# A change to a kernel

A Trainium2 kernel in raw Bass. Each change is traced through the code before it is run; then its result is given, and at the end why.

## The inputs

From the reference program:

~~~python
D_MODEL = 1024
BATCH = 1
SEQ = 1024
DEPTH = 1
DEC_BATCH = 1
DEC_SEQ = 512
PAST_LEN = 128
D_MIX = D_MODEL
D_RWKV = D_MIX // 2
RWKV_HEAD = 64
RWKV_HEADS = D_RWKV // RWKV_HEAD
D_HGRN = D_MIX - D_RWKV
HGRN_HEAD = 128
HGRN_HEADS = D_HGRN // HGRN_HEAD
DECAY_LORA = 64
AAA_LORA = 64
GATE_LORA = 128
HGRN_CHUNK = 32
N_GROUPS = 4
EXPERTS_PER_GROUP = 8
N_EXPERTS = N_GROUPS * EXPERTS_PER_GROUP
TOP_K_IN_GROUP = 2
D_EXPERT = 512
MOE_BLOCK = 128
NORM_EPS = 1e-6
HGRN_NORM_EPS = 1e-5
LNX_EPS = RWKV_HEAD * 1e-5
C_R = 0
C_K = C_R + D_RWKV
C_V = C_K + D_RWKV
C_WD = C_V + D_RWKV
C_AD = C_WD + 2 * DECAY_LORA
C_GD = C_AD + 2 * AAA_LORA
C_RWKV_END = C_GD + GATE_LORA
C_Q = C_RWKV_END
C_F = C_Q + D_HGRN
C_I = C_F + 2 * D_HGRN
C_G = C_I + D_HGRN
D_IN = C_G + D_HGRN
kernel_name = "hymba_rwkv7_hgrn2_hmoe_encoder"
~~~

The reference program's inputs, by name, type and shape:

~~~text
x_prompt: float32 [1, 1024, 1024]
x_sample: float32 [1, 512, 1024]
norm1_w: float32 [1, 1024]
w_in: float32 [1, 1024, 4480]
mu_shift: float32 [1, 1920]
rwkv_w0: float32 [1, 2, 512]
rwkv_w2: float32 [1, 2, 64, 512]
rwkv_a0: float32 [1, 2, 512]
rwkv_a2: float32 [1, 2, 64, 512]
rwkv_g2: float32 [1, 128, 512]
rwkv_k_k: float32 [1, 512]
rwkv_k_a: float32 [1, 512]
rwkv_r_k: float32 [1, 8, 64]
rwkv_lnx_w: float32 [1, 512]
rwkv_lnx_b: float32 [1, 512]
hgrn_lb: float32 [2, 2, 512]
hgrn_gnorm_w: float32 [1, 128]
w_out: float32 [1, 1024, 1024]
norm2_w: float32 [1, 1024]
router_group_w: float32 [1, 1024, 4]
router_group_b: float32 [1, 4]
router_expert_w: float32 [1, 1024, 32]
router_expert_b: float32 [1, 32]
moe_w_gate: float32 [1, 32, 1024, 512]
moe_w_up: float32 [1, 32, 1024, 512]
moe_w_down: float32 [1, 32, 512, 1024]
final_norm_w: float32 [1024]
~~~

## The kernel

This version passes the check below. Parts that the changes do not touch are left out, as marked.

~~~python
from contextlib import ExitStack
import numpy as np
import concourse.bass as bass
from concourse import mybir
F32 = mybir.dt.float32
I32 = mybir.dt.int32
U32 = mybir.dt.uint32
ALU = mybir.AluOpType
ACT = mybir.ActivationFunctionType
AX_X = mybir.AxisListType.X
P = 128
D = 1024
KT = D // P
SEQ_P, SEQ_S = 1024, 512
T = SEQ_P + SEQ_S
SPAN = 512
SPANS = T // SPAN
TILES = T // P
CH = 32
# ... lines 20 to 23 left out
CW = SPAN // CH
# ... lines 25 to 29 left out
NG, EG, NE, DE = 4, 8, 32, 512
KD = DE // P
NBLK = 2 * T // P + NE - 1
NBLK += NBLK % 2
NUNIT = 4 * P
# ... lines 35 to 37 left out
COLS = [(h, q) for h in range(PAIRS) for q in range(4)] + [(h, 4) for h in range(GATED, PAIRS)]
# ... lines 39 to 48 left out
    last = SEQ_P // CH - 1
    return last - c if c <= last else last + CHUNKS - c
WAY = (slice(None), slice(None, None, -1))
class Marks:
    def __init__(self, sem, names, base=0):
        self.sem, self.names, self.base, self.k = sem, names.split(), base, 0
    def inc(self, name):
        assert self.names[self.k] == name, (self.names[self.k], name)
        self.k = (self.k + 1) % len(self.names)
        return self.sem, 1
    def ago(self, name, step, back):
        return None if isinstance(step, int) and step < back else self.at(name, step - back)
    def at(self, name, step):
        return self.sem, step * len(self.names) + (self.base + self.names.index(name) + 1)
class Bank:
    def __init__(self, made, read):
        self.made, self.read, self.use = made, read, {}
# ... lines 66 to 73 left out
class Kernel:
# ... lines 75 to 78 left out
    def sem(self, name):
        handle = self.nc.alloc_semaphore(name)
        self.spent.append(handle)
        return handle
    def dram(self, name, shape, dt=F32):
        return self.nc.dram_tensor(name, shape, dt, kind="Internal").ap()
    def build(self):
        nc = self.nc
        with self.ctx:
            self.keep = self.ctx
            sb = lambda n, s, dt=F32: self.ctx.enter_context(nc.sbuf_tensor(n, s, dt))
            self.ident = sb("ident", [P, P])
            self.headsum = sb("headsum", [P, P])
            self.allsum = sb("allsum", [P, P])
            self.pool_turn = self.nc.alloc_semaphore("pool_turn")
# ... lines 94 to 106 left out
            self.total = self.dram("total", (T + P, D))
            self.constants()
            with ExitStack() as hctx:
                self.hT = hctx.enter_context(nc.sbuf_tensor("hT", [P, KT, T], F32))
                with ExitStack() as wctx:
                    self.r_wcol = [wctx.enter_context(nc.sbuf_tensor(f"r_wcol{q}", [P, KT, P], F32)) for q in range(3)]
# ... lines 113 to 121 left out
            self.dest = [sb(f"dest{k}", [P, TILES], U32) for k in range(2)]
            self.expert = sb("expert", [P, NBLK], I32)
            self.unit = sb("unit", [P, NBLK + 4], I32)
            self.rounds = sb("rounds", [P, 1], I32)
            self.routing_tiles(sb)
            self.y = sb("y", [P, 2 * PAIRS, T])
            weight = lambda n, s: sb("e_" + n, s)
            self.wg, self.wu, self.wd = [weight("wg0", [P, KT, DE])], [weight("wu0", [P, KT, DE])], [weight("wd0", [P, KD, D])]
            self.wg.append(weight("wg1", [P, KT, DE]))
            self.wg_loaded, self.wu_loaded, self.wd_loaded = ([self.sem(f"e_{n}_loaded{u}") for u in range(2)]
                                                              for n in ("wg", "wu", "wd"))
# ... lines 133 to 145 stand in the diff
                    self.route()
                if self.upto >= 8:
                    self.experts()
            if self.upto >= 9:
                self.combine()
# ... lines 151 to 157 left out
    def waits(self, eng, *waits):
        for w in waits:
            if w is not None:
                eng.wait_ge(*w)
    def hold_sp(self, sp, *waits):
        self.waits(sp, *waits)
    def hold_pe(self, pe, *waits):
        self.waits(pe, *waits)
    def store_tokens(self, eng, dst, src, s, cols, sem):
        t0 = s * SPAN
        tiles = src[:].rearrange("p (i n) -> p i n", n=P)
        eng.dma_start(dst[0, t0:t0 + SPAN, cols].rearrange("(i p) n -> p i n", p=P), tiles).then_inc(sem, 16)
        by_step = dst[1, :, cols].rearrange("(c k) n -> k c n", k=CH)
        for q in range(P // CH):
            first = step_of(s * CW + q)
            rows = by_step[:, first - (CW - P // CH):first + 1:P // CH][:, ::-1]
            eng.dma_start(rows, tiles[q * CH:(q + 1) * CH]).then_inc(sem, 16)
    def constants(self):
        nc = self.nc
        made = self.sem("const_made")
        with nc.Block() as block:
            @block.gpsimd
            def _(pool):
                nc.gpsimd.memset(self.ident[:], 0.0).then_inc(made, 1)
                nc.gpsimd.memset(self.headsum[:], 1.0).then_inc(made, 1)
                nc.gpsimd.memset(self.allsum[:], 1.0).then_inc(made, 1)
                pool.wait_ge(made, 3)
                nc.gpsimd.affine_select(out=self.ident[:], in_=self.ident[:], compare_op=ALU.not_equal, fill=1.0,
                                        base=0, pattern=[[-1, P]], channel_multiplier=1).then_inc(made, 1)
                nc.gpsimd.affine_select(out=self.headsum[:, 0:RH], in_=self.headsum[:, 0:RH], compare_op=ALU.is_gt,
                                        fill=0.0, base=RH, pattern=[[0, RH]], channel_multiplier=-1).then_inc(made, 1)
                nc.gpsimd.affine_select(out=self.headsum[:, RH:], in_=self.headsum[:, RH:], compare_op=ALU.is_ge,
                                        fill=0.0, base=-RH, pattern=[[0, RH]], channel_multiplier=1).then_inc(made, 1)
                pool.wait_ge(made, 6)
    def norm_in(self):
        nc = self.nc
        RING = 4
        with ExitStack() as ctx:
# ... lines 196 to 201 left out
            x_loaded = [self.sem(f"n_x_loaded{u}") for u in range(RING)]
            w_loaded = self.sem("n_w_loaded")
            act_q = Marks(self.sem("n_act_squares"), "squares")
            act_r = Marks(self.sem("n_act_scaled"), "root scaled")
# ... lines 206 to 209 left out
            src = lambda t: self.a["x_prompt"][0, t * P:(t + 1) * P] if t * P < SEQ_P else \
                self.a["x_sample"][0, t * P - SEQ_P:(t + 1) * P - SEQ_P]
            with nc.Block() as block:
                @block.sync
                def _(sp):
                    def load(t):
                        self.waits(sp, act_r.ago("scaled", t, RING))
                        sp.dma_start(x[t % RING][:], src(t)).then_inc(x_loaded[t % RING], 16)
# ... lines 218 to 270 left out
    def project_rwkv(self):
# ... lines 272 to 274 left out
        at = [s * SPAN if s < SEQ_P // SPAN else s * SPAN + 2 for s in range(SPANS)]
        W = T + 2
        with ExitStack() as ctx:
            sb = lambda n, s, dt=F32: ctx.enter_context(nc.sbuf_tensor(n, s, dt))
            psum = lambda n: ctx.enter_context(nc.psum_tensor(n, [P, SPAN], F32))
# ... lines 280 to 326 left out
            AHEAD = 2
# ... lines 328 to 332 left out
            with nc.Block() as block:
                @block.sync
                def _(sp):
# ... lines 336 to 351 left out
                    def load_gate(h):
                        c = C_G + h * P
                        self.hold_sp(sp, pe_proj.at(f"p{3 * h + 2}", PAIRS))
                        sp.dma_start(wcol[h][:], a["w_in"][0, :, c:c + P].rearrange("(k p) n -> p k n", p=P)
                                     ).then_inc(w_loaded[h], 16)
# ... lines 357 to 419 left out
                def _(eng):
# ... lines 421 to 488 left out
                    def first():
# ... lines 490 to 510 left out
                def _(eng):
# ... lines 512 to 519 left out
                    def norm_sq(v):
                        if v < NORMS:
                            j, s = divmod(v, SPANS)
                            self.waits(eng, dve_mix.at("mixed0", j + 1), pe_norm.ago("turned", v, 1))
                            nc.scalar.activation(ksq[:], mixed[(j + 1) % 2][0][:, at[s]:at[s] + SPAN], ACT.Square,
                                                 scale=k_k[:, j:j + 1]).then_inc(*act_norm.inc("sq"))
# ... lines 526 to 735 left out
    def mix_rwkv_project_hgrn(self, spent):
# ... lines 737 to 740 left out
        RING = 4
# ... lines 742 to 746 left out
        with ExitStack() as ctx:
            sb = lambda n, s, dt=F32: ctx.enter_context(nc.sbuf_tensor(n, s, dt))
            psum = lambda n, s: ctx.enter_context(nc.psum_tensor("m_ps_" + n, s, F32))
# ... lines 750 to 816 left out
            def place(k, s, turned=False):
                first = SPANS * sum(2 if q == 1 else 1 for _, q in COLS[:k])
# ... lines 819 to 835 left out
            with nc.Block() as block:
# ... lines 837 to 1052 left out
                def _(eng):
# ... lines 1054 to 1065 left out
                    def unit(k, s, turned):
                        h, q = COLS[k]
                        self.waits(eng, pe_h.at("unit", place(k, s, turned)))
                        src = pp[(SPANS * k + s) % 2][:]
# ... lines 1070 to 1084 left out
                    def logs(m):
                        h, d = m // 2, m % 2
                        for s in range(SPANS):
                            self.waits(eng, dve_k.at(f"k{s}", m))
                            nc.scalar.activation(fl[m % 2][:, span(s)], fl[m % 2][:, span(s)], ACT.Ln,
                                                 scale=olb[:, d, h:h + 1], bias=lb[:, d, h:h + 1]
# ... lines 1091 to 1144 left out
                def _(eng):
# ... lines 1146 to 1203 left out
                    def scaled(m, s):
                        d, u = m % 2, (3 * m + s) % 2
                        self.waits(eng, act_e.at(f"ek{s}", m))
                        nc.vector.tensor_tensor(kqst[u][:, 1, WAY[d]], split(qs[:, span(s)]), kqst[u][:, 1, WAY[d]], ALU.mult
                                                ).then_inc(*dve_q.inc(f"Q{s}"))
                        nc.vector.tensor_tensor(kqst[u][:, 0, WAY[d]], split(kf[m % 2][:, span(s)]), kqst[u][:, 0, WAY[d]],
                                                ALU.mult).then_inc(*dve_q.inc(f"K{s}"))
# ... lines 1211 to 1264 left out
    def routing_tiles(self, sb):
        NT = 2
# ... lines 1267 to 1271 left out
        self.token = [sb(f"q_token{k}", [P, TILES, 3], U32) for k in range(2)]
        self.gate = [token[:, :, 2].bitcast(F32) for token in self.token]
# ... lines 1274 to 1282 left out
        self.before = [sb(f"q_before{u}", [P, NT, NE]) for u in range(2)]
# ... lines 1284 to 1292 left out
    def choose(self, eng, g, part):
# ... lines 1294 to 1298 left out
        wide = lambda ap, n: ap.unsqueeze(2).broadcast_to((P, NT, n))
# ... lines 1300 to 1349 left out
            v.tensor_tensor(b[:, 1], b[:, 0], self.picked[:, 0], ALU.add).then_inc(*dve.inc("second"))
# ... lines 1351 to 1357 left out
    def rank(self, eng, g, ps):
        ps = ps[:, 0:2 * NE]
# ... lines 1360 to 1373 left out
        v.tensor_scalar(self.inv[:], self.e2[:], 1.0, None, ALU.add).then_inc(*dve.inc("add"))
# ... lines 1375 to 1400 left out
    def mix_hgrn_project_out(self):
# ... lines 1402 to 1410 left out
        RING_B, RING_G, RING_X = 2, 2, 3
        with ExitStack() as ctx:
            sb = lambda n, s, dt=F32: ctx.enter_context(nc.sbuf_tensor(n, s, dt))
            psum = lambda n, s: ctx.enter_context(nc.psum_tensor("o_ps_" + n, s, F32))
# ... lines 1415 to 1435 left out
            sq, wide = ([sb(f"o_{n}{u}", [P, SPAN]) for u in range(2)] for n in ("sq", "wide"))
# ... lines 1437 to 1449 left out
            ps_y = psum("y", [P, SPAN])
# ... lines 1451 to 1464 left out
            x_loaded = [self.sem(f"o_x_loaded{u}") for u in range(RING_X)]
# ... lines 1466 to 1476 left out
            dve_x = Marks(self.sem("o_dve_x1"), "x1")
# ... lines 1478 to 1487 left out
            src = lambda t: a["x_prompt"][0, t * P:(t + 1) * P] if t * P < SEQ_P else \
# ... lines 1489 to 1495 left out
            def fillers():
# ... lines 1497 to 1506 left out
                def late(name, n, cost, *more):
                    if 0 <= n < TILES:
                        out.append((name, (n,) + more, cost, 0))
# ... lines 1510 to 1589 left out
            schedule(turn_k=lambda c, d: bank_k.claim(("t", c, d)), grow=lambda c, d: bank_k.claim(("kv", c, d)),
                     out=lambda c, d: bank_o.claim(("o", c, d)), r_mean=lambda k: bank_x.claim(("mean", k)),
                     n_wide=lambda k: bank_x.claim(("wide", k)), turn=lambda n, h: bank_x.claim(("turn", n, h)),
                     n_ss=lambda k: bank_y.claim(("ss", k)), routed=lambda n: bank_y.claim(("logits", n)),
                     rank=lambda g: bank_y.claim(("rank", g)))
            with nc.Block() as block:
                @block.gpsimd
                def _(pool):
                    nc.gpsimd.memset(mask[:], 1.0).then_inc(filled, 1)
                    pool.wait_ge(filled, 1)
                    for q in range(NC):
                        r = slice(q * CH, (q + 1) * CH)
                        for d, sign in ((0, 1), (1, -1)):
                            m = mask[r, d, r]
                            nc.gpsimd.affine_select(out=m, in_=m, compare_op=ALU.is_ge, fill=0.0,
                                                    base=0, pattern=[[sign, CH]], channel_multiplier=-sign
                                                    ).then_inc(filled, 1)
                            if q:
                                nc.gpsimd.memset(mask[r, d, 0:q * CH], 0.0).then_inc(filled, 1)
# ... lines 1609 to 1615 stand in the diff
                    nc.gpsimd.iota(self.count_i[:], [[1, NE]], base=0, channel_multiplier=0)
                    nc.gpsimd.memset(self.strict[:], 1.0).then_inc(filled, 1)
                    pool.wait_ge(filled, FILLED + 1)
                    nc.gpsimd.affine_select(out=self.strict[:], in_=self.strict[:], compare_op=ALU.is_gt, fill=0.0, base=0,
                                            pattern=[[1, P]], channel_multiplier=-1).then_inc(*self.index.inc("made"))
# ... lines 1621 to 1627 left out
                def _(sp):
# ... lines 1629 to 1660 left out
                    def load_x(n):
                        if n < TILES:
                            u = n % RING_X
                            if n >= RING_X:
                                self.waits(sp, bank_x.full(("turn", n - RING_X, 1)), (h2_stored[u], n // RING_X * 16))
                            sp.dma_start(work[u][:], src(FINISHED[n])).then_inc(x_loaded[u], 16)
                    def store_h2(n):
                        self.waits(sp, dve_t.at("h2", n))
                        t = FINISHED[n]
                        sp.dma_start(self.h2[t * P:(t + 1) * P], work[n % RING_X][:]).then_inc(h2_stored[n % RING_X], 16)
                    def x1(n):
                        t = FINISHED[n]
                        self.waits(sp, dve_x.at("x1", n))
                        for r in (t, TILES) if n == 0 else (t,):
                            sp.dma_start(self.total[r * P:(r + 1) * P].rearrange("p (k n) -> p k n", k=KY), self.x1_of(t)
# ... lines 1676 to 1682 stand in the diff
                            load_kq(c + 2)
                    def out(c, d):
                        if d and c + 2 < TILES:
                            load_v(c + 2)
                    sp.dma_start(decay[:], self.hdecay.rearrange("d j p c -> p (d j) c")).then_inc(decay_loaded, 16)
# ... lines 1688 to 1692 left out
                    with nc.allow_non_contiguous_dma(reason="small weights"):
                        load_g(0)
                        for dst, w in ((lnw[:], a["rwkv_lnx_w"][0].rearrange("(t p) -> p t", p=P)),
                                       (lnb[:], a["rwkv_lnx_b"][0].rearrange("(t p) -> p t", p=P)),
                                       (gn[:], a["hgrn_gnorm_w"][0].rearrange("(p o) -> p o", o=1))):
                            sp.dma_start(dst, w).then_inc(scales_loaded, 16)
                        load_g(1)
                        load_v(1)
                    def r_mean(k):
# ... lines 1702 to 1704 left out
                        elif k == KY:
                            self.waits(sp, self.index.at("unused", 0))
                            rows = self.slots.rearrange("(p k) o -> p k o", p=P)
                            for q in range(NUNIT // P):
                                sp.dma_start(rows[:, q * P:(q + 1) * P], self.unused[:]).then_inc(self.cleared, 16)
                        elif k == KY + 1:
                            with nc.allow_non_contiguous_dma(reason="small weights"):
                                for dst, w in ((n2w[:], a["norm2_w"].partition_broadcast(P)),
# ... lines 1713 to 1716 left out
                                    sp.dma_start(dst, w).then_inc(params, 16)
# ... lines 1718 to 1720 left out
                    schedule(scores=scores, out=out, scanned=scanned, x1=x1, r_mean=r_mean, n_wide=lambda k: load_g(k + RING_G),
                             turn=lambda n, h: load_x(n + RING_X) if h else store_h2(n))
# ... lines 1723 to 1726 left out
                def _(eng):
# ... lines 1728 to 1745 left out
                    def turn_k(c, d):
# ... lines 1747 to 1749 left out
                        last.then_inc(bank_k.made, 1)
# ... lines 1751 to 1784 left out
                    def half(n, h, part):
# ... lines 1786 to 1794 left out
                    def turn(n, h):
                        self.waits(eng, dve_t.at("h2", n), bank_x.free(("turn", n, h)))
                        for i in range(PAIRS):
                            c = h * PAIRS + i
                            last = nc.tensor.transpose(ps_x[:, i * P:(i + 1) * P], work[n % RING_X][:, c * P:(c + 1) * P],
                                                       self.ident[:])
                        last.then_inc(bank_x.made, 1)
# ... lines 1802 to 1810 left out
                    schedule(scores=scores, turn_k=turn_k, grow=grow, out=out, r_mean=r_mean, n_ss=n_ss, n_wide=n_wide,
                             half=half, turn=turn, routed=routed, rank=rank)
                @block.scalar
                def _(eng):
# ... lines 1815 to 1817 left out
                    def out(c, d):
                        t, second = goes_to(c, d)
# ... lines 1820 to 1855 left out
                    def turn(n, h):
                        self.waits(eng, bank_x.full(("turn", n, h)), bank_y.full(("logits", n - 1)))
                        nc.scalar.activation(h2T[:, h * SPAN:(h + 1) * SPAN], ps_x[:], ACT.Copy).then_inc(bank_x.read, 1)
# ... lines 1859 to 1861 left out
                def _(eng):
# ... lines 1863 to 1926 left out
                    def out(c, d):
                        t, second = goes_to(c, d)
# ... lines 1929 to 1951 left out
                    def n_wide(k):
                        u = k % RING_G
                        self.waits(eng, bank_x.full(("wide", k)), (scales_loaded, 16 * 3))
                        if is_r(k):
# ... lines 1956 to 1959 left out
                            self.waits(eng, bank_x.done(("wide", k)), (g_loaded[u], 32 * (k // RING_G + 1)))
# ... lines 1961 to 1964 left out
                        else:
# ... lines 1966 to 1968 left out
                            self.waits(eng, bank_x.done(("wide", k)),
                                       (g_loaded[u], 32 * ITEMS // RING_G + 16 * ((k - ITEMS) // RING_G + 1)))
                            nc.vector.tensor_tensor(rows, rows, by_k(gt[u][:]), ALU.mult).then_inc(*dve_h.inc("gated"))
                    def x1(n):
                        u = n % RING_X
                        self.waits(eng, pe_out.at("out", n), (x_loaded[u], (n // RING_X + 1) * 16))
                        nc.vector.tensor_tensor(self.x1_of(FINISHED[n]), by_k(ps_out[:]), by_k(work[u][:]), ALU.add
                                                ).then_inc(*dve_x.inc("x1"))
# ... lines 1977 to 1980 left out
                    def h2n(n):
# ... lines 1982 to 1984 left out
                        nc.vector.scalar_tensor_tensor(by_k(work[n % RING_X][:]), self.x1_of(FINISHED[n]), rq[:, n:n + 1],
                                                       by_k(n2w[:]), ALU.mult, ALU.mult).then_inc(*dve_t.inc("h2"))
# ... lines 1987 to 1998 left out
    def route(self):
# ... lines 2000 to 2002 left out
        with ExitStack() as ctx:
            sb = lambda n, s, dt=F32: ctx.enter_context(nc.sbuf_tensor("q_" + n, s, dt))
            part_i, even_i, limit_i = sb("part_i", [P, 1], I32), sb("even_i", [P, NBLK // 2], I32), sb("limit_i", [P, NJ], I32)
            part, even, limit = sb("part", [P, 1]), sb("even", [P, NBLK // 2]), sb("limit", [P, NJ])
            ones = sb("ones", [P, NE])
            over = sb("over", [P, NE, NJ])
            nb, end, past, skip = (sb(n, [P, NE]) for n in ("nb", "end", "past", "skip"))
            which, begun_at, unit_f, rounds_f = (sb(n, [P, 1]) for n in ("which", "begun_at", "unit_f", "rounds_f"))
            begun = sb("begun", [P, NBLK // 2])
            table = sb("table", [P, 2, CH])
            ps_rank = ctx.enter_context(nc.psum_tensor("q_ps_rank", [P, 2 * P], F32))
            ps_count = ctx.enter_context(nc.psum_tensor("q_ps_count", [P, NE], F32))
            ps_table = ctx.enter_context(nc.psum_tensor("q_ps_table", [P, 2 * P], F32))
            pool = Marks(self.sem("q_pool"), "limits")
            dve = Marks(self.sem("q_plan"), "part even limit ones over nb nb1 end past which skip begun_at unit unit1 last "
                        "table0 table1 expert unit_i "
                        "begun rounds_f rounds")
            pos = Marks(self.sem("q_pos"), "pos")
            pe = Marks(self.sem("q_pe_plan"), "rank count table")
# ... lines 2022 to 2048 stand in the diff
                @block.tensor
                def _(eng):
                    self.rank(eng, G, ps_rank).then_inc(*pe.inc("rank"))
                    self.waits(eng, self.dve_q.at("carry", G))
                    nc.tensor.matmul(ps_count[:], self.allsum[:], self.before[1 - G % 2][:, 0], start=True, stop=True
                                     ).then_inc(*pe.inc("count"))
                    self.waits(eng, dve.at("table1", 0))
                    for n in range(2):
                        last = nc.tensor.matmul(ps_table[0:CH, n * P:(n + 1) * P], table[:, n], self.ident[:], start=True,
# ... lines 2058 to 2060 left out
                def _(eng):
# ... lines 2062 to 2074 left out
                    v.tensor_tensor(over[:], ps_count[:].unsqueeze(2).broadcast_to((P, NE, NJ)),
                                    limit[:].unsqueeze(1).broadcast_to((P, NE, NJ)), ALU.is_gt).then_inc(*dve.inc("over"))
# ... lines 2077 to 2089 left out
                    v.scalar_tensor_tensor(unit_f[:], which[:], float(T // P), part[:], ALU.mult, ALU.add
                                           ).then_inc(*dve.inc("unit"))
                    after("unit")
                    v.tensor_tensor(unit_f[:], unit_f[:], begun_at[:], ALU.subtract).then_inc(*dve.inc("unit1"))
                    v.tensor_scalar(which[:], which[:], float(NE - 1), None, ALU.min).then_inc(*dve.inc("last"))
# ... lines 2095 to 2097 left out
                    self.waits(eng, pe.at("table", 0))
                    v.tensor_copy(self.expert[0:CH], ps_table[0:CH, 0:NBLK]).then_inc(*dve.inc("expert"))
                    v.tensor_copy(self.unit[0:CH], ps_table[0:CH, P:P + NBLK + 4]).then_inc(*dve.inc("unit_i"))
                    v.tensor_scalar(begun[:], even[:], end[:, NE - 1:NE], None, ALU.is_lt).then_inc(*dve.inc("begun"))
                    after("begun")
# ... lines 2103 to 2128 stand in the diff
            sb = lambda n, s, dt=F32: ctx.enter_context(nc.sbuf_tensor("e_" + n, s, dt))
            psum = lambda n, w: ctx.enter_context(nc.psum_tensor("e_ps_" + n, [P, w], F32))
            wg, wu, wd = self.wg, self.wu, self.wd
            slots, x = self.e_slots, self.e_x
            row = [sb(f"row{u}", [P, 2], U32) for u in range(2)]
# ... lines 2134 to 2249 stand in the diff
        with ExitStack() as ctx:
            sb = lambda n, s, dt=F32: ctx.enter_context(nc.sbuf_tensor("c_" + n, s, dt))
            AHEAD = 6
            x = [sb(f"x{u}", [P, D]) for u in range(AHEAD)]
            out, junk = ([sb(f"{n}{u}", [P, D]) for u in range(2)] for n in ("out", "junk"))
            fw = sb("fw", [P, D])
            ss, rq = sb("ss", [P, TILES]), sb("rq", [P, TILES])
            fw_loaded = self.sem("c_fw_loaded")
            x_loaded = [self.sem(f"c_x_loaded{u}") for u in range(AHEAD)]
            stored = [self.sem(f"c_stored{u}") for u in range(2)]
            act = Marks(self.sem("c_act"), "sq root")
            dve_n = Marks(self.sem("c_dve_normed"), "meansq inv out")
            with nc.Block() as block:
# ... lines 2263 to 2270 stand in the diff
                    sp.dma_start(fw[:], self.a["final_norm_w"].partition_broadcast(P)).then_inc(fw_loaded, 16)
                    def load(t):
                        u = t % AHEAD
                        self.waits(sp, dve_n.ago("out", t, AHEAD))
                        sp.dma_start(x[u][:], self.total[t * P:(t + 1) * P]).then_inc(x_loaded[u], 16)
# ... lines 2276 to 2287 left out
                def _(eng):
                    for t in range(TILES):
                        u = t % 2
                        self.waits(eng, (x_loaded[t % AHEAD], (t // AHEAD + 1) * 16), act.ago("sq", t, 2))
# ... lines 2292 to 2329 left out
~~~

## The check

Each version is built for the chip and then run in the instruction-level simulator with its race detector on. The run must end, and the outputs must be finite and agree with the reference within bounds. A version can fail by a data race, a semaphore race, a deadlock, NaN or inf, wrong values, a read of memory that it has not written, or a refusal by the build. The simulator fills memory that was never written with NaN and refuses most reads of bytes that still belong to an earlier tile.

## Change 1, to the kernel above

~~~diff
--- before.py
+++ after.py
@@ -133,13 +133,19 @@
             if self.upto >= 5:
                 self.mix_hgrn_project_out()
             self.e_slots = sb("e_slots", [P, NBLK + 4, 3], U32)
-            self.e_idx = [sb(f"e_idx{u}", [P, 1], U32) for u in range(2)]
+            self.e_tok = sb("e_tok", [P, NBLK + 4, 12], U32)
+            self.e_quarter = sb("e_quarter", [P, 4], U32)
+            self.e_row = sb("e_row", [P, 4], U32)
+            self.e_idx = [sb(f"e_idx{u}", [P, 4], U32) for u in range(2)]
             self.e_x_loaded = [self.sem(f"e_x_loaded{u}") for u in range(2)]
             self.e_slots_loaded = self.sem("e_slots_loaded")
             self.e_first_loaded = self.sem("e_first_loaded")
+            self.e_tok_loaded = self.sem("e_tok_loaded")
+            self.e_quarters = self.sem("e_quarters")
+            self.e_row_made = self.sem("e_tokens_taken")
             self.e_idx_made = self.sem("e_idx_made")
             with ExitStack() as ectx:
-                self.e_x = [sb(f"e_x{u}", [P, D]) for u in range(2)]
+                self.e_x = [sb(f"e_x{u}", [P, 4, D // 4]) for u in range(2)]
                 self.wu.append(ectx.enter_context(nc.sbuf_tensor("e_wu1", [P, KT, DE], F32)))
                 self.wd.append(ectx.enter_context(nc.sbuf_tensor("e_wd1", [P, KD, D], F32)))
                 if self.upto >= 7:
@@ -1609,7 +1615,7 @@
                     pool.wait_ge(filled, FILLED)
                     nc.gpsimd.iota(self.unused[:, :, 1], [[1, P]], base=T, channel_multiplier=0)
                     for k in range(2):
-                        nc.gpsimd.iota(self.token[k][:, :, 0], [[P, TILES]], base=0, channel_multiplier=1)
+                        nc.gpsimd.iota(self.token[k][:, :, 0], [[4 * P, TILES]], base=0, channel_multiplier=4)
                         nc.gpsimd.iota(self.token[k][:, :, 1], [[P, TILES]], base=0, channel_multiplier=1)
                     nc.gpsimd.memset(self.unused[:, :, 2], 0)
                     nc.gpsimd.memset(self.unused[:, :, 0], 0).then_inc(*self.index.inc("unused"))
@@ -1676,7 +1682,8 @@
                                          ).then_inc(total_stored, 16)
                     def scanned():
                         self.waits(sp, bank_o.full(("o", TILES - 1, 1)), bank_k.done(("kv", TILES - 1, 1)))
-                        self.load_gate_up(sp, 0, 0)
+                        self.load_gate(sp, 0, 0)
+                        self.load_up(sp, 0, 0)
                         self.load_down(sp, 0, 0)
                     def scores(c):
                         if c + 2 < TILES:
@@ -2022,27 +2029,31 @@
             with nc.Block() as block:
                 @block.sync
                 def _(sp):
-                    self.waits(sp, (self.e_x_loaded[0], 16), dve.at("expert", 0))
+                    self.waits(sp, (self.e_x_loaded[0], 64), dve.at("expert", 0))
                     second = sp.value_load(self.expert[0:1, 1:2], min_val=0, max_val=NE - 1)
-                    self.load_gate_up(sp, second, 1)
-                    self.load_down(sp, second, 1)
+                    self.load_gate(sp, second, 1)
+                    self.load_up(sp, second, 1)
                 @block.gpsimd
                 def _(eng):
+                    for q in range(4):
+                        nc.gpsimd.memset(self.e_quarter[CH * q:CH * q + CH], q).then_inc(self.e_quarters, 1)
+                    self.waits(eng, (self.e_quarters, 4))
                     nc.gpsimd.iota(part_i[:], [[0, 1]], base=0, channel_multiplier=1)
                     nc.gpsimd.iota(even_i[:], [[2, NBLK // 2]], base=0, channel_multiplier=0)
                     nc.gpsimd.iota(limit_i[:], [[P, NJ]], base=P, channel_multiplier=0).then_inc(*pool.inc("limits"))
                     self.scatter(eng, G)
                     eng.wait_ge(self.scattered, 2 * TILES * 16)
                     with nc.allow_non_contiguous_dma(reason="pairs of indices"):
-                        eng.dma_start(self.e_slots[:, 0:1], self.by_unit()[0:1].rearrange("o p k -> p o k")
-                                      ).then_inc(self.e_first_loaded, 16)
+                        self.load_tokens(eng, slice(0, 1), 0, self.e_first_loaded)
                         self.waits(eng, dve.at("unit_i", 0))
                         for b in range(1, 4):
-                            self.load_slots(eng, slice(b, b + 1))
+                            self.load_tokens(eng, slice(b, b + 1), self.unit_of(eng, slice(b, b + 1)), self.e_tok_loaded)
                         self.waits(eng, (self.e_first_loaded, 16))
                         self.gather(eng, 0, 0, slice(0, 1))
-                        self.waits(eng, (self.e_slots_loaded, 48))
+                        self.waits(eng, (self.e_tok_loaded, 48))
                         self.gather(eng, 1, 1, slice(1, 2))
+                        for b in range(4):
+                            self.load_slots(eng, slice(b, b + 1), self.unit_of(eng, slice(b, b + 1)))
                 @block.scalar
                 def _(eng):
                     self.weigh(eng, G)
@@ -2103,26 +2114,39 @@
                     v.tensor_reduce(rounds_f[:], begun[:], AX_X, ALU.add).then_inc(*dve.inc("rounds_f"))
                     after("rounds_f")
                     v.tensor_copy(self.rounds[:], rounds_f[:]).then_inc(*dve.inc("rounds"))
-    def load_gate_up(self, sp, e, u):
-        for dst, name, loaded in ((self.wg, "moe_w_gate", self.wg_loaded), (self.wu, "moe_w_up", self.wu_loaded)):
-            src = self.a[name][0].rearrange("e (p c) n -> (e p) c n", c=KT)[bass.ds(e * P, P)]
-            sp.dma_start(dst[u][:], src).then_inc(loaded[u], 16)
+    def load_gate(self, sp, e, u):
+        src = self.a["moe_w_gate"][0].rearrange("e (p c) n -> (e p) c n", c=KT)[bass.ds(e * P, P)]
+        sp.dma_start(self.wg[u][:], src).then_inc(self.wg_loaded[u], 16)
+    def load_up(self, sp, e, u):
+        src = self.a["moe_w_up"][0].rearrange("e (p c) n -> (e p) c n", c=KT)[bass.ds(e * P, P)]
+        sp.dma_start(self.wu[u][:], src).then_inc(self.wu_loaded[u], 16)
     def load_down(self, sp, e, u):
         src = self.a["moe_w_down"][0].rearrange("e (c p) n -> p (e c) n", p=P)[:, bass.ds(e * KD, KD)]
         sp.dma_start(self.wd[u][:], src).then_inc(self.wd_loaded[u], 16)
     def by_unit(self):
         return self.slots.rearrange("(b p) o -> b p o", p=P)
-    def load_slots(self, eng, b):
-        at = eng.value_load(self.unit[0:1, b], min_val=0, max_val=NUNIT - 1)
-        eng.dma_start(self.e_slots[:, b], self.by_unit()[bass.ds(at, 1)].rearrange("o p k -> p o k")
+    def unit_of(self, eng, b):
+        return eng.value_load(self.unit[0:1, b], min_val=0, max_val=NUNIT - 1)
+    def load_slots(self, eng, b, unit):
+        src = self.slots.rearrange("(b j g) k -> b g j k", j=CH, g=4)[bass.ds(unit, 1)]
+        eng.dma_start(self.e_slots[:, b], src.rearrange("o g j k -> g (o j) k")
                       ).then_inc(self.e_slots_loaded, 16)
+    def load_tokens(self, eng, b, unit, loaded):
+        src = self.slots.rearrange("(b j g) k -> b j (g k)", j=CH, g=4)[bass.ds(unit, 1)]
+        eng.dma_start(self.e_tok[:, b], src.broadcast_to((4, CH, 12))
+                      ).then_inc(loaded, 16)
     def gather(self, eng, b, u, at):
-        self.nc.gpsimd.tensor_copy(self.e_idx[u][:], self.e_slots[:, at, 0]).then_inc(self.e_idx_made, 1)
+        self.nc.gpsimd.tensor_copy(self.e_row[:].unsqueeze(1), self.e_tok[:, at, 0:12:3]).then_inc(self.e_row_made, 1)
+        self.waits(eng, (self.e_row_made, b + 1))
+        eng.sem_inc(self.pool_turn, 1)
+        self.nc.gpsimd.tensor_tensor(self.e_idx[u][:], self.e_row[:], self.e_quarter[:], ALU.add).then_inc(self.e_idx_made, 1)
         self.waits(eng, (self.e_idx_made, b + 1))
-        eng.sem_inc(self.pool_turn, 1)
-        self.nc.gpsimd.indirect_dma_start(
-            self.e_x[u][:], None, self.h2, bass.IndirectOffsetOnAxis(ap=self.e_idx[u][:, 0:1], axis=0)
-        ).then_inc(self.e_x_loaded[u], 16)
+        for g in range(4):
+            eng.sem_inc(self.pool_turn, 1)
+            self.nc.gpsimd.indirect_dma_start(
+                self.e_x[u][:, g], None, self.h2.rearrange("t (q e) -> (t q) e", q=4),
+                bass.IndirectOffsetOnAxis(ap=self.e_idx[u][:, g:g + 1], axis=0)
+            ).then_inc(self.e_x_loaded[u], 16)
     def experts(self):
         nc = self.nc
         with ExitStack() as ctx:
@@ -2134,116 +2158,144 @@
             gate = [r[:, 1:2].bitcast(F32) for r in row]
             xT, y = ([sb(f"{n}{u}", [P, D]) for u in range(2)] for n in ("xT", "y"))
             silu, hid = sb("silu", [P, DE]), [sb(f"hid{u}", [P, DE]) for u in range(2)]
-            ps_g, ps_u, ps_t, ps_y = psum("g", DE), psum("u", DE), psum("t", D), psum("y", D)
-            slots_loaded = self.e_slots_loaded
-            row_made = self.sem("e_row_made")
+            ps_g, ps_u, ps_y = psum("g", DE), psum("u", DE), psum("y", D)
+            slots_loaded, tok_loaded = self.e_slots_loaded, self.e_tok_loaded
+            row_made = self.sem("e_place_made")
             y_free = self.sem("e_y_free")
             x_loaded = self.e_x_loaded
             y_stored = self.sem("e_y_stored")
-            pe_x = Marks(self.sem("e_pe_x"), "turned")
-            pe = Marks(self.sem("e_pe"), "gate up down", base=6)
-            act_x = Marks(self.sem("e_act_x"), "turned")
+            pe = Marks(self.sem("e_pe"), "gate late up", base=6)
             act = Marks(self.sem("e_act"), "silu y", base=2)
-            dve = Marks(self.sem("e_dve"), "hid y", base=2)
+            dve = Marks(self.sem("e_dve"), "y hid", base=2)
             dve_x = Marks(self.sem("e_dve_x"), "turned")
-            def blocks(eng, body):
+            down = lambda b: pe.at("late", b + 1)
+            y_act, y_dve = (lambda b: act.at("y", b + 1)), (lambda b: dve.at("y", b + 1))
+            def blocks(eng, body, last):
+                body(0, 0, 0)
+                body(1, 1, 0)
                 rounds = eng.value_load(self.rounds[0:1, 0:1], min_val=1, max_val=NBLK // 2)
-                with eng.Fori(0, rounds) as half:
+                with eng.Fori(1, rounds) as half:
                     for u in range(2):
                         body(half * 2 + u, u, half)
-                return rounds
+                last(rounds * 2, rounds)
             with nc.Block() as block:
                 @block.sync
                 def _(sp):
+                    expert = lambda b: sp.value_load(self.expert[0:1, bass.ds(b, 1)], min_val=0, max_val=NE - 1)
                     rounds = sp.value_load(self.rounds[0:1, 0:1], min_val=1, max_val=NBLK // 2)
+                    before = expert(1)
+                    self.load_down(sp, before, 1)
                     with sp.Fori(1, rounds) as half:
-                        for u in range(2):
-                            b = half * 2 + u
-                            e = sp.value_load(self.expert[0:1, bass.ds(b, 1)], min_val=0, max_val=NE - 1)
-                            self.hold_sp(sp, pe.at("up", b - 2))
-                            self.load_gate_up(sp, e, u)
-                            self.hold_sp(sp, pe.at("down", b - 2))
-                            self.load_down(sp, e, u)
+                        first, second = expert(half * 2), expert(half * 2 + 1)
+                        self.hold_sp(sp, pe.at("gate", half * 2 - 2))
+                        self.load_gate(sp, first, 0)
+                        self.hold_sp(sp, pe.at("up", half * 2 - 2))
+                        self.load_up(sp, first, 0)
+                        self.hold_sp(sp, pe.at("gate", half * 2 - 1))
+                        self.load_gate(sp, second, 1)
+                        self.hold_sp(sp, down(half * 2 - 2))
+                        self.load_down(sp, first, 0)
+                        self.hold_sp(sp, pe.at("up", half * 2 - 1))
+                        self.load_up(sp, second, 1)
+                        self.hold_sp(sp, down(half * 2 - 1))
+                        self.load_down(sp, second, 1)
                 @block.gpsimd
                 def _(eng):
                     with nc.allow_non_contiguous_dma(reason="pairs of indices"):
                         eng.sem_inc(y_free, 2)
-                        self.waits(eng, pe_x.at("turned", 0))
+                        self.waits(eng, dve_x.at("turned", 0))
                         self.gather(eng, 2, 0, slice(2, 3))
                         def body(b, u, half):
+                            self.waits(eng, dve_x.at("turned", b + 1), (tok_loaded, b * 16 + 48))
+                            eng.sem_inc(self.pool_turn, 1)
+                            self.gather(eng, b + 3, 1 - u, bass.ds(b + 3, 1))
+                            unit = self.unit_of(eng, bass.ds(b + 4, 1))
+                            self.load_tokens(eng, bass.ds(b + 4, 1), unit, tok_loaded)
+                            self.load_slots(eng, bass.ds(b + 4, 1), unit)
+                            self.waits(eng, (slots_loaded, b * 16 + 64))
+                            eng.sem_inc(self.pool_turn, 1)
                             nc.gpsimd.tensor_copy(row[u][:].unsqueeze(1), slots[:, bass.ds(b, 1), 1:3]).then_inc(row_made, 1)
-                            self.waits(eng, (row_made, b + 1), act.at("y", b), dve.at("y", b))
+                            self.waits(eng, (row_made, b + 1), y_act(b), y_dve(b))
                             eng.sem_inc(self.pool_turn, 1)
                             nc.gpsimd.indirect_dma_start(
                                 self.total, bass.IndirectOffsetOnAxis(ap=row[u][:, 0:1], axis=0), y[u][:], None,
                                 compute_op=ALU.add
                             ).then_inc(y_stored, 16)
-                            self.waits(eng, pe_x.at("turned", b + 1), (slots_loaded, b * 16 + 48))
-                            eng.sem_inc(self.pool_turn, 1)
-                            self.gather(eng, b + 3, 1 - u, bass.ds(b + 3, 1))
-                            self.load_slots(eng, bass.ds(b + 4, 1))
                             self.waits(eng, (y_stored, b * 16 + 16))
                             eng.sem_inc(y_free, 1)
-                        blocks(eng, body)
+                        blocks(eng, body, lambda n, rounds: None)
                 @block.tensor
                 def _(eng):
                     eng.sem_inc(pe.sem, 6)
-                    def turn(b, u, half):
-                        self.hold_pe(eng, (x_loaded[u], half * 16 + 16),
-                                     None if isinstance(b, int) else act_x.at("turned", b - 1),
-                                     None if isinstance(b, int) else dve_x.at("turned", b - 1))
-                        for c in range(KT):
-                            last = nc.tensor.transpose(ps_t[:, c * P:(c + 1) * P], x[u][:, c:D:KT], self.ident[:])
-                        last.then_inc(*pe_x.inc("turned"))
-                    turn(0, 0, 0)
-                    def body(b, u, half):
-                        self.hold_pe(eng, act_x.at("turned", b), dve_x.at("turned", b))
-                        for name, w, ps, loaded in (("gate", wg, ps_g, self.wg_loaded), ("up", wu, ps_u, self.wu_loaded)):
-                            self.hold_pe(eng, (loaded[u], half * 16 + 16))
-                            for q in range(KD):
-                                for c in range(KT):
-                                    last = nc.tensor.matmul(ps[:, q * P:(q + 1) * P], w[u][:, c, q * P:(q + 1) * P],
-                                                            xT[u][:, c * P:(c + 1) * P], start=c == 0,
-                                                            stop=c == KT - 1)
-                            last.then_inc(*pe.inc(name))
-                        turn(b + 1, 1 - u, half + u)
-                        self.hold_pe(eng, dve.at("hid", b), act.at("y", b - 1), dve.at("y", b - 1),
-                                     (self.wd_loaded[u], half * 16 + 16))
+                    def wide(b, u, half, name):
+                        w, ps, loaded = {"gate": (wg, ps_g, self.wg_loaded), "up": (wu, ps_u, self.wu_loaded)}[name]
+                        self.hold_pe(eng, (loaded[u], half * 16 + 16))
+                        for q in range(KD):
+                            for c in range(KT):
+                                last = nc.tensor.matmul(ps[:, q * P:(q + 1) * P], w[u][:, c, q * P:(q + 1) * P],
+                                                        xT[u][:, c * P:(c + 1) * P], start=c == 0, stop=c == KT - 1)
+                        return last
+                    def late(b, u, half):
+                        self.hold_pe(eng, dve.at("hid", b), y_act(b - 1), y_dve(b - 1), (self.wd_loaded[u], half * 16 + 16))
                         for n in range(2):
                             for q in range(KD):
                                 last = nc.tensor.matmul(ps_y[:, n * 512:(n + 1) * 512], hid[u][:, q * P:(q + 1) * P],
                                                         wd[u][:, q, n * 512:(n + 1) * 512],
                                                         start=q == 0, stop=q == KD - 1)
-                        last.then_inc(*pe.inc("down"))
-                    blocks(eng, body)
+                        return last
+                    def body(b, u, half):
+                        self.hold_pe(eng, dve_x.at("turned", b), act.at("silu", b - 1))
+                        gate = wide(b, u, half, "gate")
+                        if isinstance(b, int) and b == 0:
+                            gate.then_inc(pe.sem, 2)
+                            pe.inc("gate"), pe.inc("late")
+                        else:
+                            gate.then_inc(*pe.inc("gate"))
+                            late(b - 1, 1 - u, half + u - 1).then_inc(*pe.inc("late"))
+                        self.hold_pe(eng, dve.at("hid", b - 1))
+                        wide(b, u, half, "up").then_inc(*pe.inc("up"))
+                    def last(n, rounds):
+                        late(n - 1, 1, rounds - 1).then_inc(pe.sem, 2)
+                    blocks(eng, body, last)
                 @block.scalar
                 def _(eng):
                     eng.sem_inc(act.sem, 2)
-                    def turn(b, u):
-                        self.waits(eng, pe_x.at("turned", b), pe.at("up", b - 2))
-                        nc.scalar.activation(xT[u][:, 0:512], ps_t[:, 0:512], ACT.Copy).then_inc(*act_x.inc("turned"))
-                    turn(0, 0)
+                    def scaled(b, u):
+                        self.waits(eng, down(b), (y_free, b + 1), (row_made, b + 1))
+                        return nc.scalar.activation(y[u][:, 0:512], ps_y[:, 0:512], ACT.Copy, scale=gate[u])
                     def body(b, u, half):
                         self.waits(eng, pe.at("gate", b), dve.at("hid", b - 1))
-                        nc.scalar.activation(silu[:], ps_g[:], ACT.Silu).then_inc(*act.inc("silu"))
-                        turn(b + 1, 1 - u)
-                        self.waits(eng, pe.at("down", b), (y_free, b + 1), (row_made, b + 1))
-                        nc.scalar.activation(y[u][:, 0:512], ps_y[:, 0:512], ACT.Copy, scale=gate[u]).then_inc(*act.inc("y"))
-                    blocks(eng, body)
+                        made = nc.scalar.activation(silu[:], ps_g[:], ACT.Silu)
+                        if isinstance(b, int) and b == 0:
+                            made.then_inc(act.sem, 2)
+                            act.inc("silu"), act.inc("y")
+                        else:
+                            made.then_inc(*act.inc("silu"))
+                            scaled(b - 1, 1 - u).then_inc(*act.inc("y"))
+                    blocks(eng, body, lambda n, rounds: scaled(n - 1, 1).then_inc(act.sem, 2))
                 @block.vector
                 def _(eng):
                     eng.sem_inc(dve.sem, 2)
-                    def turn(b, u):
-                        self.waits(eng, pe_x.at("turned", b), pe.at("up", b - 2))
-                        nc.vector.tensor_copy(xT[u][:, 512:], ps_t[:, 512:]).then_inc(*dve_x.inc("turned"))
-                    turn(0, 0)
+                    def turn(b, u, half):
+                        self.waits(eng, (x_loaded[u], half * 64 + 64), pe.at("up", b - 2))
+                        nc.vector.transpose(xT[u][:].rearrange("p (c g j) -> p g c j", g=4, j=CH),
+                                            x[u][:].rearrange("p g (i c) -> p g c i", c=KT)).then_inc(*dve_x.inc("turned"))
+                    turn(0, 0, 0)
+                    def scaled(b, u):
+                        self.waits(eng, down(b), (y_free, b + 1), (row_made, b + 1))
+                        return nc.vector.tensor_scalar(y[u][:, 512:], ps_y[:, 512:], gate[u], None, ALU.mult)
                     def body(b, u, half):
-                        self.waits(eng, pe.at("up", b), act.at("silu", b), pe.at("down", b - 2))
-                        nc.vector.tensor_tensor(hid[u][:], ps_u[:], silu[:], ALU.mult).then_inc(*dve.inc("hid"))
-                        turn(b + 1, 1 - u)
-                        self.waits(eng, pe.at("down", b), (y_free, b + 1), (row_made, b + 1))
-                        nc.vector.tensor_scalar(y[u][:, 512:], ps_y[:, 512:], gate[u], None, ALU.mult).then_inc(*dve.inc("y"))
-                    blocks(eng, body)
+                        turn(b + 1, 1 - u, half + u)
+                        if not (isinstance(b, int) and b == 0):
+                            scaled(b - 1, 1 - u).then_inc(*dve.inc("y"))
+                        self.waits(eng, pe.at("up", b), act.at("silu", b), down(b - 2))
+                        made = nc.vector.tensor_tensor(hid[u][:], ps_u[:], silu[:], ALU.mult)
+                        if isinstance(b, int) and b == 0:
+                            made.then_inc(dve.sem, 2)
+                            dve.inc("y"), dve.inc("hid")
+                        else:
+                            made.then_inc(*dve.inc("hid"))
+                    blocks(eng, body, lambda n, rounds: scaled(n - 1, 1).then_inc(dve.sem, 1))
     def combine(self):
         nc = self.nc
         EPS = 1e-6
@@ -2263,8 +2315,8 @@
                 @block.gpsimd
                 def _(eng):
                     rounds = eng.value_load(self.rounds[0:1, 0:1], min_val=1, max_val=NBLK // 2)
-                    self.waits(eng, (self.e_x_loaded[0], rounds * 16 + 32), (self.e_x_loaded[1], rounds * 16 + 16),
-                               (self.e_slots_loaded, rounds * 32 + 48))
+                    self.waits(eng, (self.e_x_loaded[0], rounds * 64 + 128), (self.e_x_loaded[1], rounds * 64 + 64),
+                               (self.e_slots_loaded, rounds * 32 + 64), (self.e_tok_loaded, rounds * 32 + 48))
                     eng.sem_inc(self.pool_turn, 1)
                 @block.sync
                 def _(sp):
~~~

### Trace

1. The diff, hunk by hunk.
- Setup: adds `e_tok` [P,60,12], `e_quarter`, `e_row`, four-wide `e_idx`, three semaphores; `e_x` becomes [P,4,256].
- Iota: `token[...,0]` becomes 4·token.
- `scanned`: gate and up loads are split.
- `route`: waits for 64 on `e_x_loaded[0]`, drops the second down load, fills `e_quarter`, loads tokens, gathers twice, then issues four `load_slots`.
- Helpers: new slot layout; `gather` issues four indirect DMAs.
- `experts`: blocks 0 and 1 are peeled, the down product runs one block late, `ps_t` goes, the turn moves to a vector 32×32 transpose.
- `combine`: new final counts.

2. Do indices and layout still meet? `e_tok` partition 32q+j holds the triples of slots 4j..4j+3, and `0:12:3` takes their 4·token. `e_quarter` adds q. The largest row is 4·1535+3 = 6143, inside the 6144 quarter rows. Then `e_x[32q+j,g,8i+c]` is feature 256q+8i+c of slot 4j+g. The transpose puts it on partition 32q+i, column 128c+32g+j. That is feature 8p+c, as the weights' `(p c)` wants, and output row 32g+j. `load_slots` puts slot 4j+g on partition 32g+j. The layouts agree.

3. Are the new operands legal and written first? The transpose has three free dims of 4, 8, 32 and 32-wide blocks, SBUF to SBUF, as the Trainium skill's vector page describes. `e_quarter` is memset in four 32-partition parts and waited at 4. `e_row` copies 12:3, four values, after its load is waited: `e_first_loaded` 16 for block 0, `e_tok_loaded` 48 for blocks 1..3. The DMA destinations [128,1,12] and [128,1,3] match 4·32·12 and 4·32·3 elements. Nothing printed forbids the differing split.

4. PE marks: base 6, three names. Block 0's gate adds 2, giving 8 = `late` step 0; up gives 9. Block 1: gate 10, late(0) 11 = `down(0)`, up 12. A middle block, 10: gate 37, late(9) 38 = `down(9)`, up 39. The end adds 2 to 6+3n, giving 3n+8 = `down(n-1)`. ACT: block 0 reaches 4, silu(1) 5, y(0) 6; the end gives 2n+4 = `y_act(n-1)`. DVE: block 0 reaches 4, y(0) 5, hid(1) 6; the end gives 2n+3 = `y_dve(n-1)`. The counts agree.

5. Can the new order deadlock? PE block b needs turned(b), made in DVE body b-1 before that body's other work. Late(b-1) needs hid(b-1) and y(b-2), both from bodies b-1. DVE body b turns b+1 after up(b-1), scales b-1 after late(b-1), then waits up(b), which follows late(b-1) on PE. Pool body b waits turned(b+1), whose gather was body b-2 or the prologue, and issues gather b+3 before waiting for y(b). SP waits in PE order: gate, up, next gate, down, up, down; down(2h-1) follows gate(2h), whose weight is already being loaded. No cycle.

6. Buffer reuse. `xT[u]` waits up(b-2). `hid[u]` waits `down(b-2)`. `ps_g` waits silu(b-1), `ps_u` waits hid(b-1), `ps_y` waits both y halves. `y[u]` waits `y_free`, raised after the full `y_stored`. Gather b+3 overwrites `e_x[1-u]` and `e_idx[1-u]` after turned(b+1), which itself waited for all 64 of that slot. `e_row` is free because gather b+2 waited its `e_idx_made`. `wd1`'s moved load gives the same first 16. These close.

7. Final counts. With n = 2R, gathers 0..2R+2 give slot 0 64R+128 and slot 1 64R+64. Token loads on `e_tok_loaded` are 3+2R, giving 32R+48. Slot loads are 4+2R, giving 32R+64. All four match `combine`. The largest index, b+4 = 59, fits 60 entries.

8. Is every wait on `tok_loaded` exact? Body 0 waits 48 with three loads issued, then issues block 4. Body 1 waits 64 with four issued. Nothing later is in flight at either wait, so each is the full count.

9. Is the wait on `slots_loaded` equally exact? `route` issues four loads (64 in all). Body 0 then runs `self.load_slots(eng, bass.ds(b + 4, 1), unit)`, a fifth load on that semaphore, and only afterwards `self.waits(eng, (slots_loaded, b * 16 + 64))`. So 80 increments may arrive and the wait asks for 64. The removed body waited `b * 16 + 48` before issuing its load, with exactly that many outstanding.

10. Could queue order close this? All five loads are Pool DMAs. The Trainium skill's DMA page says the 16 engines finish independently, that each posts +1, and that with two DMAs in flight on one semaphore a later DMA's early completions can fill the count. An engine's own increments land in order, yet thirteen engines at 5 make 65 while three stand at 0. By queue order alone the wait could pass with parts of block 0's slots not landed, and `tensor_copy(row[u]..., slots[:, bass.ds(b, 1), 1:3])` reads them.

11. Does an indirect chain cover the early loads? In `experts`, before body 0's wait, pool waits `turned(0)`, `turned(1)`, `tok_loaded` and its own marks. These prove gathers and token loads, not slot loads. Data being four loads old makes lateness unlikely in time, but orders nothing.

12. Middle and last trips. Body 1 issues load 5, total 96, and waits 80. Body 10 issues load 14, total 240, and waits 224. Body n-1 has 16n+64 issued and waits 16n+48. Every trip carries one load too many in flight, so the ambiguity never drains until `combine`.

13. Contrast inside the code: block 0's token load has its own `e_first_loaded`, exactly because its wait of 16 is taken while blocks 1..3 are loading. `slots_loaded` has no such separation.

14. Weighing. Layout, marks, reuse and progress close. What remains is the `slots_loaded` wait, which increments of a younger load can satisfy on every trip. Values would probably be right in a normal timing, so the forecast is a report by the race detector on that semaphore, with the unordered read of `e_slots` as its consequence. The remaining doubt is whether the detector takes same-queue Pool loads as ordered.

Verdict before the run: it fails with a semaphore race (chance of passing: 30 in 100).

### Result

The version passed the check. It also gave the right result on a Trainium2 chip.

## Why change 1 passed

A near version failed with a data race:

~~~text
RaceCondition: Serialization hazard (Pool instruction with Q7 core 0 writing SBUF partitions 32-47 then Pool instruction with Q7 core 2 writing SBUF partitions 32-47): the earlier instruction is Pool instruction #149 and engine Pool is only synchronized with Pool instructions through #147 when the current instruction issues; two Q7 cores both reading, or both writing, the same 16 SBUF partitions at the same time can corrupt data and hang the Pool engine (seen on trn2 hardware). Make the Pool engine wait for the earlier instruction's completion before it issues the current one.
Earlier instruction:
[cut]
~~~

From that version to this one:

~~~diff
--- before.py
+++ after.py
@@ -2038,4 +2038,5 @@
                     for q in range(4):
                         nc.gpsimd.memset(self.e_quarter[CH * q:CH * q + CH], q).then_inc(self.e_quarters, 1)
+                    self.waits(eng, (self.e_quarters, 4))
                     nc.gpsimd.iota(part_i[:], [[0, 1]], base=0, channel_multiplier=1)
                     nc.gpsimd.iota(even_i[:], [[2, NBLK // 2]], base=0, channel_multiplier=0)
@@ -2048,5 +2049,5 @@
                         for b in range(1, 4):
                             self.load_tokens(eng, slice(b, b + 1), self.unit_of(eng, slice(b, b + 1)), self.e_tok_loaded)
-                        self.waits(eng, (self.e_first_loaded, 16), (self.e_quarters, 4))
+                        self.waits(eng, (self.e_first_loaded, 16))
                         self.gather(eng, 0, 0, slice(0, 1))
                         self.waits(eng, (self.e_tok_loaded, 48))
~~~

The place most easily broken is the start of `route`'s Pool block. Four memsets write `self.e_quarter[CH * q:CH * q + CH]`, 32 partitions each, and full-height iotas follow.

Cores are counted from the operand's start partition. The q=1 memset starts at 32, so its core 0 writes 32-47. An iota starting at 0 writes 32-47 with core 2. Different buffers do not help, because the partitions are the same.

The near version waited for `(self.e_quarters, 4)` only before the first gather, after the iotas. Its message names exactly cores 0 and 2 on 32-47. Pool was synchronized through #147, so #149 is likely the q=1 memset and the current instruction likely the `part_i` iota. The message does not name them by source line. In the passing version `self.waits(eng, (self.e_quarters, 4))` stands directly before that iota, so all four memsets are complete. The memsets themselves use disjoint partitions.

These other risks close as traced: the quarter index peaks at 6143, the transpose matches the weight layout, the PE, ACT and DVE marks agree, and `combine` waits for 64R+128, 64R+64, 32R+64 and 32R+48.

The trace in hindsight. The forecast was wrong. Step 3 took the wait at 4 only as "written before read" and never compared the memsets' start partitions with the neighbouring iotas, the most fragile new spot.

Step 9 counts correctly: body 0 has 80 issued and waits for 64. Step 11 speaks of body 0; step 12's claim that the ambiguity never drains until `combine` is false. In body b≥1 the full wait `(tok_loaded, b * 16 + 48)` covers token load b+3, issued after slot load b. The DMA page says every SWDGE engine posts its +1 as a strongly ordered write, after that engine's earlier writes. So slot load b has landed; body b-1's full wait on `y_stored`, whose DMA was issued after slot load b+3, covers the rest of the count in the same way, and the ambiguity does not persist on every trip.

Only body 0 lacks that cover: the token loads that its wait counts precede the slot loads in issue order. The checker reported nothing on that wait, and the chip result was right. Step 14 repeats the false "on every trip" and turned this into a likely report despite its own stated doubt about same-queue loads.

To carry over. Before calling a shared DMA count ambiguous on every trip, look for a full wait on a later DMA that covers the earlier one.
